# A change to a kernel

A Trainium2 kernel in raw Bass. Each change is traced through the code before it is run; then its result is given, and at the end why.

## The inputs

From the reference program:

~~~python
D_MODEL = 1024
BATCH = 1
SEQ = 512
DEPTH = 2
CHUNK = 64
N_MIXERS = 4
Q_BLOCK = 128
EPS = 1e-6
SUBLN_EPS = 1e-5
NEG = -1e30
N_BUCKETS = 32
MAX_DISTANCE = 128
N_ATT_HEADS = 8
DA_HEADS = N_ATT_HEADS
DA_DIM = D_MODEL // (2 * DA_HEADS)
DA_VDIM = 2 * DA_DIM
CONV_WIDTH = 31
SA_HEADS = N_ATT_HEADS
SA_DIM = D_MODEL // SA_HEADS
SA_LATENT = 256
IDX_HEADS = 8
IDX_DIM = 64
TOPK_MAX = 256
SA_QBLOCK = 64
SA_IN = D_MODEL + SA_LATENT + IDX_HEADS * IDX_DIM + IDX_DIM + IDX_HEADS
SG_CHUNK = 128
SG_WIDTH = 2 * D_MODEL
SG_GROUPS = 8
FFN_DIM = 2816
FFN_CONV = 3
kernel_name = "hybrid_streaming_interleaved_trunk"
~~~

The reference program's inputs, by name, type and shape:

~~~text
x: float32 [1, 512, 1024]
c: float32 [1, 1024]
rel_table: float32 [32, 8]
ada_w: float32 [2, 1024, 6144]
ada_b: float32 [2, 6144]
norm_g: float32 [2, 2, 1024]
final_g: float32 [1024]
da_w_in: float32 [1, 1024, 3072]
da_lam: float32 [1, 4, 64]
da_subln_g: float32 [1, 128]
da_w_out: float32 [1, 1024, 1024]
cv_w_pw1: float32 [1, 1024, 2048]
cv_b_pw1: float32 [1, 2048]
cv_w_dw: float32 [1, 31, 1024]
cv_b_dw: float32 [1, 1024]
cv_ln_g: float32 [1, 1024]
cv_ln_b: float32 [1, 1024]
cv_w_pw2: float32 [1, 1024, 1024]
cv_b_pw2: float32 [1, 1024]
sa_w_in: float32 [0, 1024, 1864]
sa_kv_g: float32 [0, 256]
sa_w_uk: float32 [0, 256, 8, 128]
sa_w_uv: float32 [0, 256, 8, 128]
sa_w_out: float32 [0, 1024, 1024]
sg_w_in: float32 [0, 1024, 4096]
sg_b_in: float32 [0, 4096]
sg_ln_g: float32 [0, 2048]
sg_ln_b: float32 [0, 2048]
sg_w_s: float32 [0, 8, 128, 128]
sg_b_s: float32 [0, 8, 128]
sg_w_out: float32 [0, 2048, 1024]
sg_b_out: float32 [0, 1024]
ff_w_up: float32 [2, 1024, 5632]
ff_w_dw: float32 [2, 3, 5632]
ff_b_dw: float32 [2, 5632]
ff_w_down: float32 [2, 2816, 1024]
~~~

## The kernel

This version passes the check below. Parts that the changes do not touch are left out, as marked.

~~~python
from contextlib import ExitStack
from math import exp
import numpy as np
import concourse.bass as bass
from concourse import mybir
F32 = mybir.dt.float32
F32R = mybir.dt.float32r
ALU = mybir.AluOpType
ACT = mybir.ActivationFunctionType
P = 128
D = 1024
S = 512
DK = D // P
HEADS = 8
HD = D // (2 * HEADS)
# ... lines 16 to 19 left out
TAPS = 31
# ... lines 21 to 30 left out
TRI = (0, 1, 3, 6, 10)
COPIES = 16
PARAMS = {}
PARAM_COLS = 0
# ... lines 35 to 37 left out
    PARAMS[_name] = PARAM_COLS
# ... lines 39 to 57 left out
LATE0 = 4 + 8 * HEADS
# ... lines 59 to 61 left out
MID = 5
LATE = 7
MID_CH, LATE_CH = 12, 12 + MID
SHIFT = (0, 24, 48, 72)
GATE = (16, 40, 64, 88)
HI_AT = (0, 2 * DK, 3 * DK, 5 * DK)
POOL_TAPS, PE_TAPS = 7, 4
# ... lines 69 to 73 left out
class Count:
# ... lines 75 to 80 left out
    def tick(self):
        self.n += 1
        return 1
    def now(self, back=0):
        v = self.start + self.n - back
        return v + self.i * self.step if self.step else v
# ... lines 87 to 90 left out
def trunk(nc, w_tiles, ada_w, params, x_in, consts, table, lam, scratch, out):
    with ExitStack() as ctx:
        cursor = [(nc.sbuf_base + 63) // 64 * 64]
        def at(name, shape, dtype, offset):
            return nc.alloc_sbuf_tensor_at(name, shape, dtype, offset=offset)
        offset_of = {}
# ... lines 97 to 101 left out
        def sem(name):
            return ctx.enter_context(nc.semaphore(name))
        x = sb("x", [P, DK, S])
        prm = sb("prm", [P, PARAM_COLS])
        mod = sb("mod", [P, 96])
# ... lines 107 to 111 left out
        ones = sb("ones", [P, P])
# ... lines 113 to 119 left out
        h_base = cursor[0]
        h_hi = sb("h_hi", [P, DK, S], F32R)
        h_lo = sb("h_lo", [P, DK, S], F32R)
        pad_g = sb("pad_g", [P, S + 2])
# ... lines 124 to 126 left out
        rms = sb("rms", [P, S])
# ... lines 128 to 140 left out
        bias = sb("bias", [P, HEADS, S])
# ... lines 142 to 148 left out
        acc = at("acc", [P, S], F32, offset_of["pad_g"])
        o_sq = at("o_sq", [P, S], F32, offset_of["pad_v"])
        tables = at("tables", [P, RELS_PAD + P], F32, o_base)
        onehot, mask = tables[0:N_BUCKETS, 0:RELS_PAD], tables[:, RELS_PAD:RELS_PAD + P]
        o_at = o_base + 4 * (RELS_PAD + P)
        v_even = at("v_even", [P, S], F32, offset_of["v_hi"])
        v_odd = at("v_odd", [P, S], F32, offset_of["v_lo"])
        tab = at("tab", [N_BUCKETS, P], F32, o_at)
        rel_rows = at("rel_rows", [P, RELS_PAD], F32, o_at + 4 * P)
        lam_t = at("lam_t", [P, 4, HD], F32, o_at + 4 * P + 4 * RELS_PAD)
        lam_p = at("lam_p", [P, 2, HD], F32, o_at + 4 * P + 4 * RELS_PAD + 16 * HD)
        first_sums = (acc[:], v_t[:], v_even[:], v_odd[:])
        piece_bytes = 4 * 2 * S
        homes_of_pieces = [offset_of["ada_buf"] + piece_bytes * n for n in range(2)]
        homes_of_pieces += [offset_of[t] + piece_bytes * (2 + n) for t in ("h_hi", "h_lo") for n in range(2)]
        homes_of_pieces += [qk_base + piece_bytes * n for n in range(4)]
        homes_of_pieces += [offset_of["z"] + piece_bytes * n for n in range(6)]
        ada_first = [at(f"ada_first{p}", [P, 2, S], F32, o) for p, o in enumerate(homes_of_pieces)]
        a_lo_at = offset_of["a_lo"]
# ... lines 168 to 174 stand in the diff
        acc_p = sb("acc_p", [P, 2, S])
        prod = sb("prod", [P, PRODS, S])
        sig = sb("sig", [P, S])
        diag = sb("diag", [P, 2, pe_taps_of(DK - 1), P])
        delta = sb("delta", [P, S])
        rstd = sb("rstd", [P, S])
        dev_sq = sb("dev_sq", [P, DK, S])
        assert cursor[0] <= end
        psum = ctx.enter_context(nc.psum_tensor("psum", [P, 8, S], F32))
        SC, PT, OB = 3, 5, 7
        FIRST_TURNS, FIRST_SQ, FIRST_SUM, FIRST_OUT, TABLE_AT = (4, 5), 4, 5, 3, 6
        WARM = 3
        def turn(n, m):
# ... lines 188 to 194 stand in the diff
        ada_first_landed = [sem(f"ada_first_landed{n}") for n in range(16)]
        lam_in, first_sum = sem("lam_in"), sem("first_sum")
# ... lines 197 to 201 left out
        pool_mean = sem("pool_mean")
        mask_done = sem("mask_done")
        lo_done = sem("lo_done")
        bias_ready = sem("bias_ready")
        pool_conv = sem("pool_conv")
# ... lines 207 to 214 stand in the diff
        pt_hi_done = sem("pt_hi_done")
        o_copied, o_squared, ms_read, o_inv = sem("o_copied"), sem("o_squared"), sem("ms_read"), sem("o_inv")
        pad_ready, silu_done, a_hi_done = sem("pad_ready"), sem("silu_done"), sem("a_hi_done")
# ... lines 218 to 225 stand in the diff
        o_done, ms_done, ysum_mm, dsq_mm = sem("o_done"), sem("ms_done"), sem("ysum_mm"), sem("dsq_mm")
        dve_step = sem("dve_step")
# ... lines 228 to 231 left out
        sc_read = sem("sc_read")
# ... lines 233 to 238 left out
        delta_ready = sem("delta_ready")
        taps_mm = sem("taps_mm")
        shift_ready, dev_ready, var_ready, ln_t = sem("shift_ready"), sem("dev_ready"), sem("var_ready"), sem("ln_t")
        def col(name, n=0):
            if isinstance(n, int):
                return prm[:, PARAMS[name] + n:PARAMS[name] + n + 1]
            return prm[:, bass.ds(n + PARAMS[name], 1)]
        def mcol(n):
            return mod[:, n:n + 1] if isinstance(n, int) else mod[:, bass.ds(n, 1)]
        def tile_of(t, n):
            return t[:, n, :] if isinstance(n, int) else t[:, bass.ds(n, 1), :].rearrange("p o s -> p (o s)")
        def f(t):
            return t.bitcast(F32)
        def lin(i, base, step):
            return base + step * i if isinstance(i, int) else i * step + base
        def piece(t, n):
            return t[n] if isinstance(n, int) else t[bass.ds(n, 1)].rearrange("o p n -> p (o n)")
        EPS5, NEG_LAM, SUB_G, EPS6, LSUM, LEXP, TABLE = 0, 1, 2, 3, 4, 6, 50
        GATE_COL = 40
        NM, SM, RS = 8, 16, 24
        def sm(n, k=1):
            return small[:, n:n + k]
        def slot_of(ph, i, l):
            pg = ph.per_group
            if ph is OUT and isinstance(i, int) and i == 1 and l < 2:
                return 2 + 3 * l
            return 3 * (l // pg) + l % pg
        def z_of(i, mp):
            w = P * (i + 1)
            at_ = 2 * P * TRI[i] + mp * w
            return z[:, at_:at_ + w]
# ... lines 270 to 284 left out
        def _(sp):
            sp.dma_start(prm[:], params).then_inc(params_in, 16)
# ... lines 287 to 320 left out
            sp.wait_ge(ada_mm, 1)
# ... lines 322 to 343 left out
            def load_late(i, q):
                sp.wait_ge(ada_used, lin(i, 2 * (4 * LATE_CH + q - 3), 16))
# ... lines 346 to 383 left out
        def _(pool):
            nc.gpsimd.memset(ones[:], 1.0).then_inc(ones_ready, 1)
            def lo_tile(ph, i, l):
# ... lines 387 to 389 left out
                nc.gpsimd.tensor_tensor(w_lo[:, slot, 0:k], w_raw[:, (ph.tile + l) % 2, 0:k],
                                        f(w_hi[:, slot, 0:k]), ALU.subtract).then_inc(lo_done, 1)
# ... lines 392 to 402 left out
            def bias_copy(g, par):
                nc.gpsimd.tensor_copy(tmps[par][:], tile_of(bias, g)).then_inc(bias_ready, 1)
# ... lines 405 to 418 left out
            with pool.Fori(0, 3) as it:
                for c in range(2):
                    for j in range(3):
                        lo_tile(HEAD_FROM_2, it, 3 * c + j)
                    pool.wait_ge(sc_read, lin(it, SC0 + 8 * (c + 1), 16))
# ... lines 424 to 441 left out
                conv_part(PW1.bodies - 1, c)
            for l in range(2, 4):
# ... lines 444 to 450 stand in the diff
            for ph in (UP1, DOWN1):
                with pool.Fori(0, ph.bodies) as i:
# ... lines 453 to 455 left out
        def _(act):
# ... lines 457 to 459 left out
            nc.scalar.activation(cact[:], prm[:, PARAMS["c"]:PARAMS["c"] + DK], ACT.Silu).then_inc(act_setup, 1)
            def split_tile(ph, i, l):
# ... lines 462 to 465 left out
                nc.scalar.activation(w_hi[:, slot, 0:k], w_raw[:, t % 2, 0:k], ACT.Copy).then_inc(hi_done, 1)
            def slots_free(ph, i, c):
                act.wait_ge(used, lin(i, ph.group + c - 1, 2))
            def split_group(ph, i, c):
                slots_free(ph, i, c)
                for j in range(ph.per_group):
# ... lines 472 to 482 stand in the diff
                    act.wait_ge(sq_added, m - 1)
# ... lines 484 to 496 stand in the diff
                nc.scalar.activation(h_hi[:, m], turn(n, m), ACT.Identity,
                                     bias=mod[:, SHIFT[n] + m:SHIFT[n] + m + 1]).then_inc(h_hi_ready, 1)
            def rel_rows_out():
                act.wait_ge(pt_done, 1)
                nc.scalar.activation(rel_rows[:, 0:S], psum[:, TABLE_AT], ACT.Copy).then_inc(pt_read, 1)
                act.wait_ge(pt_done, 2)
                nc.scalar.activation(rel_rows[:, S:RELS_PAD], psum[:, 2, 0:RELS_PAD - S], ACT.Copy)\
# ... lines 504 to 513 left out
                split_tile(HEAD, 0, l)
            act.wait_ge(dve_setup, 1)
            nc.scalar.activation(sm(LEXP, 2), sm(LSUM, 2), ACT.Exp).then_inc(ms_read, 1)
# ... lines 517 to 523 stand in the diff
                    hi_of_h(n, m)
                    if m == 2:
                        slots_free(then, 0, 1)
                    if m in (2, 4):
                        split_tile(then, 0, then.per_group + (m - 2) // 2)
            def qk_hi_of(it, c, par):
                act.wait_ge(q_done, lin(it, c + 1, 2))
                nc.scalar.activation(q_hi[:, par], psum[:, 0], ACT.Copy, scale=HD ** -0.5).then_inc(qk_hi, 1)
                act.wait_ge(k_done, lin(it, c + 1, 2))
                nc.scalar.activation(k_hi[:, par], psum[:, 1], ACT.Copy).then_inc(qk_hi, 1)
            qk_hi_of(0, 0, 0)
            split_tile(HEAD, 0, 5)
            def copy_v(it, c):
                act.wait_ge(used, lin(it, c + 1, 2))
                nc.scalar.activation(v_t[:], psum[:, 2], ACT.Copy).then_inc(v_copied, 1)
            def o_high(m):
                act.wait_ge(o_normed, m + 2)
                nc.scalar.activation(h_hi[:, m], o_t[:, m], ACT.Copy).then_inc(h_hi_ready, 1)
            def attend_act(it, c, splits, next_qk, highs=False):
                def exp_of(i, mp):
                    act.wait_ge(sc_read, lin(it, SC0 + 8 * c + 2 * i + mp + 1, 16))
# ... lines 545 to 547 left out
                    nc.scalar.activation(to, z_of(i, mp), ACT.Exp, bias=sm(NM + 2 * i + mp), scale=-1.0,
                                         accum_out=sm(SM + 2 * i + mp)).then_inc(exps, 1)
                def pt_hi_of(i):
                    act.wait_ge(pt_done, lin(it, PT0 + 5 * c + 2 + i, 10))
                    nc.scalar.activation(pt_hi[:, 0:i + 1, P * i:P * (i + 1)],
                                         psum[:, PT + (i + 1) % 2, 0:P * (i + 1)].rearrange("p (j q) -> p j q", q=P),
                                         ACT.Copy).then_inc(pt_hi_done, 1)
# ... lines 555 to 562 left out
                nc.scalar.activation(v_hi[:].rearrange("p j d -> p (j d)"), psum[:, PT],
                                     ACT.Copy).then_inc(v_hi_done, 1)
# ... lines 565 to 592 left out
                nc.scalar.activation(tile_of(o_t, lin(it, c, 2)), psum[:, OB], ACT.Copy).then_inc(o_copied, 1)
                act.wait_ge(o_normed, lin(it, c + 1, 2))
                nc.scalar.activation(o_sq[:], psum[:, OB], ACT.Square).then_inc(o_squared, 1)
# ... lines 596 to 601 left out
                nc.scalar.activation(o_sq[:], psum[:, OB], ACT.Ln, bias=sm(EPS5),
                                     scale=1.0 / (2 * HD)).then_inc(ms_read, 1)
                act.wait_ge(ms_read, lin(it, c + 2, 2))
                nc.scalar.activation(o_sq[:], o_sq[:], ACT.Exp, scale=-0.5).then_inc(o_inv, 1)
# ... lines 606 to 612 left out
            def squares(i, c, base, per_group):
                for j in range(per_group):
# ... lines 615 to 617 left out
                    nc.scalar.activation(tmps[n % 2][:], tile_of(x, lin(i, n, 2 * per_group)),
                                         ACT.Square).then_inc(sq_ready, 1)
            def residual_phase(ph, then, base, per_group):
# ... lines 621 to 625 left out
                else:
                    with act.Fori(0, ph.bodies - 1) as i:
                        for c in range(2):
                            squares(i, c, base, per_group)
# ... lines 630 to 636 stand in the diff
            def up_phase(ph, then, layer):
                def group(i, c, nxt):
                    w = [col("ff", lin(i, 8 * (FM * layer + c) + n, 16)) for n in range(8)]
                    m = lin(i, c, 2)
                    act.wait_ge(used, lin(i, ph.group + c + 1, 2))
                    if not (isinstance(i, int) and i == 0):
                        act.wait_ge(act_ready, lin(i, FM * layer + c - 1, 2))
                    nc.scalar.activation(taps_g[c], psum[:, 2 * c], ACT.Identity, bias=w[3],
                                         scale=w[2]).then_inc(pad_ready, 1)
                    nc.scalar.activation(taps_v[c], psum[:, 2 * c + 1], ACT.Identity, bias=w[7],
                                         scale=w[6]).then_inc(pad_ready, 1)
# ... lines 648 to 653 left out
                    nc.scalar.activation(tile_of(a_hi, m), psum[:, 2 * c], ACT.Copy).then_inc(a_hi_done, 1)
# ... lines 655 to 670 left out
            def conv_group(i, c, nxt, beside=()):
# ... lines 672 to 674 left out
                nc.scalar.activation(sig[:], psum[:, 2 * c + 1], ACT.Sigmoid,
                                     bias=col("b_pw1", lin(i, DK + c, 2))).then_inc(sig_ready, 1)
# ... lines 677 to 681 left out
                for n in range(pe_taps_of(t)):
                    nc.scalar.activation(diag[:, c, n], ident[:], ACT.Copy,
                                         scale=col("w_dw", lin(i, TAPS * c + POOL_TAPS + n, 2 * TAPS)))\
# ... lines 685 to 687 left out
                for n, bank in enumerate((ACC_A, ACC_B) if t < DK // 2 else (ACC_A,)):
                    tap = TAPS - 1 - n
                    nc.scalar.activation(psum[:, bank], u_pad[:, c, tap:tap + S], ACT.Copy,
                                         scale=col("w_dw", TAPS * t + tap)).then_inc(acc_started, 1)
                for n in range(POOL_TAPS):
# ... lines 693 to 696 left out
                    if n == 0:
                        nc.scalar.activation(prod[:, b % PRODS], u_pad[:, c, n:n + S], ACT.Identity,
                                             bias=col("b_dw", lin(i, c, 2)), scale=tap).then_inc(prod_ready, 1)
                    else:
                        nc.scalar.activation(prod[:, b % PRODS], u_pad[:, c, n:n + S], ACT.Copy,
                                             scale=tap).then_inc(prod_ready, 1)
# ... lines 703 to 710 left out
            def dev_square(n):
# ... lines 712 to 716 left out
                nc.scalar.activation(dev_sq[:, n], y[:, m], ACT.Square).then_inc(devsq_ready, 1)
            dev_square(0)
            conv_group(PW1.bodies - 1, 0, (PW2, 0, 0))
            for n in range(1, 4):
# ... lines 721 to 733 stand in the diff
                act.wait_ge(ln_t, m + 1)
                if m >= 2:
                    act.wait_ge(h_ready, 4 * DK + m - 1)
                nc.scalar.activation(at_, y[:, m], ACT.Silu, bias=col("ln_b", m)).then_inc(ln_silu, 1)
                act.wait_ge(ln_silu, m + 1)
                nc.scalar.activation(h_hi[:, m], at_, ACT.Copy).then_inc(h_hi_ready, 1)
# ... lines 740 to 745 left out
        def _(pe):
            def mm3(dst, slot, k, rhs_hi, rhs_lo, first, last):
                nc.tensor.matmul(dst, w_hi[:, slot, k], rhs_hi, start=first, stop=False)
# ... lines 749 to 752 left out
            def ada_product(bank, *totals, at_=0):
                for j in range(at_, at_ + 4):
                    for n, total in enumerate(totals):
                        last = nc.tensor.matmul(psum[:, bank, j:j + 1], total[:, P * (j - at_):P * (j - at_ + 1)], ones[:, 0:1],
                                                start=(n == 0), stop=(n == len(totals) - 1))
                last.then_inc(ada_mm, 1)
            def square_sum(n, last):
                first = DK * (n + 1) - last
                pe.wait_ge(sq_added, first)
# ... lines 762 to 766 left out
            def keep_warm(n):
                with pe.Fori(0, n):
                    nc.tensor.matmul(psum[:, WARM, 0:P], ones[:], ones[:], start=True, stop=True)
# ... lines 770 to 784 left out
            def first_product(ch):
# ... lines 786 to 789 left out
                last.then_inc(ada_mm, 1)
# ... lines 791 to 798 left out
            nc.tensor.matmul(psum[:, OB], ones[:], rms[:], start=True, stop=True).then_inc(first_sum, 1)
# ... lines 800 to 806 left out
            pe.wait_ge(sc_read, 2)
# ... lines 808 to 864 left out
            def attention_steps(it, c):
                def scores(i):
# ... lines 867 to 869 left out
                    for mp in range(2):
                        pe.wait_ge(sc_read, lin(it, SC0 + 8 * c + 2 * i + mp - 1, 16))
# ... lines 872 to 906 left out
                def mean_square():
                    pe.wait_ge(o_squared, lin(it, c + 1, 2))
                    nc.tensor.matmul(psum[:, OB], ones[:], o_sq[:], start=True, stop=True).then_inc(ms_done, 1)
# ... lines 910 to 927 left out
            for gap, steps in sorted(attention_steps(3, 1).items()):
                for step in steps if gap != 14 else ():
                    step()
                for c, k in chunks[gap]:
                    if (c, k) == (1, 0):
                        pe.wait_ge(sc_read, SC0 + 8 * HEADS)
# ... lines 934 to 962 left out
            def down(ph, layer):
                def group(i, c):
                    weights_ready(ph, i, c, 3)
                    n = 0
                    for j in range(3):
                        for k in range(DOWN_K[j]):
                            if isinstance(i, int) and i == 0 and c == 0:
# ... lines 970 to 974 left out
                    pe.wait_ge(act_ready, FM * (layer + 1) - 1 + c)
                    group(0, c)
# ... lines 977 to 983 stand in the diff
                ada_product(4, total[:])
            def up0_pair(i, c):
# ... lines 986 to 989 left out
            with pe.Fori(1, MID + 1) as i:
# ... lines 991 to 993 left out
            with pe.Fori(MID + 1, UP0.bodies) as i:
# ... lines 995 to 997 left out
            with pe.Fori(1, DOWN0.bodies) as i:
                for c in range(2):
                    pe.wait_ge(x_done, lin(i, DK + c - 1, 2))
# ... lines 1001 to 1010 stand in the diff
                pe.wait_ge(u_ready, t + 1)
                if t:
# ... lines 1013 to 1018 left out
            def shift_sum(m):
                pe.wait_ge(y_ready, m + 3)
                last = nc.tensor.matmul(psum[:, SHIFT_AT], ones[:], y[:, m], start=(m == 0),
# ... lines 1022 to 1024 left out
            def dev_sums(n):
# ... lines 1026 to 1030 left out
                if m >= SHIFT_TILES:
                    last = nc.tensor.matmul(psum[:, SUM_AT], ones[:], y[:, m], start=(n == 0), stop=(n == DK - 1))
                if n == DK - 1:
                    last.then_inc(ysum_mm, 1)
                pe.wait_ge(devsq_ready, n + 1)
                pe.wait_ge(shift_ready, 1)
                nc.tensor.matmul(psum[:, SQ_AT], ones[:], dev_sq[:, n], start=(n == 0),
                                 stop=(n == DK - 1)).then_inc(dsq_mm, 1)
            for t in range(DK):
# ... lines 1040 to 1042 left out
                if t == 1:
                    pe.wait_ge(sc_read, LATE0 + MID + 1)
# ... lines 1045 to 1047 left out
            pe.wait_ge(u_ready, DK - 1)
            for n in range(4):
                dev_sums(n)
# ... lines 1051 to 1060 stand in the diff
                for c in range(2):
                    pe.wait_ge(x_done, lin(i, 3 * DK + c - 1, 2))
                    group(i, c)
            square_sum(4, 1)
        @block.vector
        def _(dve):
            own = Count()
            V = nc.vector
            V.memset(sm(EPS5), SUBLN_EPS).then_inc(dve_step, own.tick())
            V.memset(sm(EPS6), EPS).then_inc(dve_step, own.tick())
            def lambda_sums():
                dve.wait_ge(lam_in, 16)
                dve.wait_ge(params_in, 16)
                V.tensor_tensor(lam_p[:], lam_t[:, 0:4:2], lam_t[:, 1:4:2], ALU.mult).then_inc(dve_step, own.tick())
                dve.wait_ge(dve_step, own.now())
                V.reduce_sum(sm(LSUM, 2), lam_p[:], mybir.AxisListType.X).then_inc(dve_setup, 1)
                V.tensor_scalar(sm(SUB_G), col("subln_g"), 1.0 - LAMBDA_INIT, None, ALU.mult).then_inc(o_normed, 1)
            def add_squares(n, buf):
                dve.wait_ge(sq_ready, n)
                V.tensor_tensor(rms[:], rms[:], tmps[buf][:], ALU.add).then_inc(sq_added, 1)
            dve.wait_ge(dve_step, own.now())
            def ada_part(buf, k, total, first_at):
                scalar = cact[:, k:k + 1]
                if k == 0:
                    V.tensor_scalar(total, buf, scalar, None, ALU.mult).then_inc(ada_used, 1)
                else:
                    dve.wait_ge(ada_used, first_at)
                    V.scalar_tensor_tensor(out=total, in0=buf, scalar=scalar, in1=total,
                                           op0=ALU.mult, op1=ALU.add).then_inc(ada_used, 1)
# ... lines 1090 to 1110 left out
            def first_out(half):
                def two(t, at_, step):
                    return t[:, at_:at_ + 2 * step].rearrange("p (a b) -> p a b", a=2)[:, :, 0:4]
                dve.wait_ge(ada_mm, 2 + half)
                V.tensor_tensor(two(mod, DK // 2 * half, DK), first_outs(half),
                                two(prm, PARAMS["ada_b"] + DK // 2 * half, DK), ALU.add).then_inc(sc_read, 1 if half else 2)
                if half:
                    dve.wait_ge(sc_read, 3)
                    dve.wait_ge(ada_mm, 4)
                    last = mod[:, DK + DK // 2:2 * DK]
                    V.tensor_tensor(last, last, psum[:, FIRST_SUM, FIRST_COL + 8:FIRST_COL + 12],
                                    ALU.add).then_inc(sc_read, 1)
            def first_gain(half):
                lo = DK // 2 * half
                dve.wait_ge(sc_read, 2 * (half + 1))
                g = PARAMS["norm_g"] + lo
                V.scalar_tensor_tensor(out=gain[:, 0, lo:lo + 4], in0=mod[:, DK + lo:DK + lo + 4], scalar=1.0,
                                       in1=prm[:, g:g + 4], op0=ALU.add, op1=ALU.mult).then_inc(dve_step, own.tick())
                dve.wait_ge(dve_step, own.now())
            def gain_of(n, lo, hi):
                s, g = SHIFT[n] + DK, PARAMS["norm_g"] + DK * n
                V.tensor_scalar(gain[:, n, lo:hi], mod[:, s + lo:s + hi], 1.0, None, ALU.add)\
                 .then_inc(dve_step, own.tick())
                dve.wait_ge(dve_step, own.now())
# ... lines 1135 to 1140 stand in the diff
                        if m >= (3 if n else 2):
                            dve.wait_ge(h_ready, HI_AT[n] + m - (2 if n else 1))
                        V.scalar_tensor_tensor(out=turn(n, m), in0=x[:, m], scalar=gain[:, n, m:m + 1],
# ... lines 1144 to 1150 stand in the diff
                                               scalar=mod[:, SHIFT[n] + m - 1:SHIFT[n] + m],
                                               in1=f(h_hi[:, m - 1]), op0=ALU.add, op1=ALU.subtract)\
                         .then_inc(h_ready, 1)
            first_squares()
            dve.wait_ge(act_setup, 1)
            first_chunk(0)
# ... lines 1157 to 1163 stand in the diff
            first_chunk(3)
            lambda_sums()
# ... lines 1166 to 1169 left out
            V.tensor_tensor(sm(NEG_LAM), sm(LEXP + 1), sm(LEXP), ALU.subtract).then_inc(dve_step, own.tick())
            dve.wait_ge(dve_step, own.now())
            V.tensor_scalar(sm(NEG_LAM), sm(NEG_LAM), -LAMBDA_INIT, None, ALU.add).then_inc(dve_step, own.tick())
# ... lines 1173 to 1179 stand in the diff
                for m in range(DK):
                    V.scalar_tensor_tensor(out=x[:, m], in0=x[:, m], scalar=col("final_g", m),
                                           in1=psum[:, OB], op0=ALU.mult, op1=ALU.mult).then_inc(t_ready, 1)
            def qk_lo_of(it, c, par):
                dve.wait_ge(qk_hi, lin(it, 2 * c + 1, 4))
                V.scalar_tensor_tensor(out=q_lo[:, par], in0=psum[:, 0], scalar=HD ** -0.5, in1=f(q_hi[:, par]),
                                       op0=ALU.mult, op1=ALU.subtract).then_inc(qk_lo, 1)
                dve.wait_ge(qk_hi, lin(it, 2 * c + 2, 4))
                V.tensor_tensor(k_lo[:, par], psum[:, 1], f(k_hi[:, par]), ALU.subtract).then_inc(qk_lo, 1)
            qk_lo_of(0, 0, 0)
            def logits(it, c, i):
# ... lines 1191 to 1193 left out
                V.memset(sm(GATE_COL + QT * (c % 2) + i), 0.0).then_inc(dve_step, own.tick())
                for mp in range(2):
                    w = P * (i + 1)
                    V.tensor_tensor_reduce(z_of(i, mp), psum[:, SC + mp, 0:w],
                                           tmps[c % 2][:, S - w:S], -1.0, HUGE, ALU.add, ALU.min,
                                           sm(NM + 2 * i + mp)).then_inc(sc_read, 1)
            def o_low(m):
                dve.wait_ge(h_hi_ready, DK + m + 1)
                V.tensor_tensor(h_lo[:, m], o_t[:, m], f(h_hi[:, m]), ALU.subtract).then_inc(h_ready, 1)
            def attend(it, c, next_qk, lows=False):
                def mix(i):
                    dve.wait_ge(exps, lin(it, 8 * c + 2 * i + 2, 16))
                    V.reciprocal(sm(RS + 2 * i, 2), sm(SM + 2 * i, 2)).then_inc(dve_step, own.tick())
                    dve.wait_ge(dve_step, own.now())
                    e1 = psum[:, OB, 0:P * (i + 1)]
                    V.tensor_scalar(e1, e1, sm(RS + 2 * i + 1), sm(NEG_LAM), ALU.mult, ALU.mult)\
                     .then_inc(dve_step, own.tick())
                    dve.wait_ge(dve_step, own.now())
                    V.scalar_tensor_tensor(out=z_of(i, 0), in0=z_of(i, 0), scalar=sm(RS + 2 * i), in1=e1,
                                           op0=ALU.mult, op1=ALU.add).then_inc(p_ready, 1)
                def pt_lo_of(i):
                    dve.wait_ge(pt_hi_done, lin(it, 4 * c + i + 1, 8))
                    cols = slice(P * i, P * (i + 1))
                    V.tensor_tensor(pt_lo[:, 0:i + 1, cols],
                                    psum[:, PT + (i + 1) % 2, 0:P * (i + 1)].rearrange("p (j q) -> p j q", q=P),
                                    f(pt_hi[:, 0:i + 1, cols]), ALU.subtract).then_inc(pt_read, 1)
# ... lines 1220 to 1231 left out
                V.tensor_tensor(v_lo[:].rearrange("p j d -> p (j d)"), psum[:, PT],
                                f(v_hi[:].rearrange("p j d -> p (j d)")), ALU.subtract).then_inc(pt_read, 1)
# ... lines 1234 to 1253 left out
                def rest_of_ada():
                    ada(3)
                    dve.wait_ge(ada_mm, lin(it, CH0 + c + 1, 2))
# ... lines 1257 to 1284 left out
            def clear_sum(n):
                dve.wait_ge(t_ready, DK * n)
                V.memset(rms[:], 0.0).then_inc(dve_step, own.tick())
                dve.wait_ge(dve_step, own.now())
# ... lines 1289 to 1293 left out
            def residual(i, c, ph, base, per_group, gate, last=False):
                dve.wait_ge(used, lin(i, ph.group + c + 1, 2))
                for j in range(per_group):
                    n = per_group * c + j
                    xt = tile_of(x, lin(i, n, 2 * per_group))
# ... lines 1299 to 1302 left out
            def ada_piece(buf, total, n, first_at):
                for kk in range(2):
                    ada_part(buf[:, kk], 2 * n + kk, total[:], first_at + (2 * n + kk))
# ... lines 1306 to 1309 left out
            def mid_out(n):
                dve.wait_ge(ada_mm, lin(n, MID_CH + 1, 1))
                c4 = lin(n, 4 * MID_CH, 4)
                to = mod[:, c4:c4 + 4] if isinstance(n, int) else mod[:, bass.ds(c4, 4)]
# ... lines 1314 to 1325 stand in the diff
                    g, v = taps_g[c], taps_v[c]
                    dve.wait_ge(pad_ready, lin(i, 2 * (FM * layer + c) + 1, 4))
                    V.scalar_tensor_tensor(out=g[:, 1:S], in0=psum[:, 2 * c, 0:S - 1], scalar=w[1], in1=g[:, 1:S],
                                           op0=ALU.mult, op1=ALU.add).then_inc(dve_step, own.tick())
                    dve.wait_ge(pad_ready, lin(i, 2 * (FM * layer + c) + 2, 4))
                    V.scalar_tensor_tensor(out=v[:, 1:S], in0=psum[:, 2 * c + 1, 0:S - 1], scalar=w[5],
                                           in1=v[:, 1:S], op0=ALU.mult, op1=ALU.add).then_inc(dve_step, own.tick())
                    dve.wait_ge(dve_step, own.now(back=1))
                    V.scalar_tensor_tensor(out=g[:, 2:S], in0=psum[:, 2 * c, 0:S - 2], scalar=w[0], in1=g[:, 2:S],
                                           op0=ALU.mult, op1=ALU.add).then_inc(conv_g, 1)
                    dve.wait_ge(dve_step, own.now())
# ... lines 1337 to 1345 left out
                if layer == 0:
# ... lines 1347 to 1360 left out
                    mid_out(MID - 1)
                    group(MID, 1)
                first = MID + 1 if layer == 0 else 0
                own.loop(4)
                with dve.Fori(first, FM // 2) as i:
                    own.body(i - first)
                    for c in range(2):
                        group(i, c)
                own.end_loop(FM // 2 - first)
# ... lines 1370 to 1376 left out
            def late_pieces(i, c):
                for q in range(4 * c, 4 * c + 4):
# ... lines 1379 to 1385 stand in the diff
                    last = isinstance(i, int) and i == DOWN0.bodies - 1 and c == 1
                    residual(i, c, DOWN0, DK, 1, GATE[1], last=last)
                    if not last:
                        late_pieces(i, c)
            with dve.Fori(0, DOWN0.bodies - 1) as i:
# ... lines 1391 to 1397 stand in the diff
            for m in range(DK):
                V.tensor_scalar(x[:, m], x[:, m], gated_bias[:, m:m + 1], None, ALU.add).then_inc(dve_step, own.tick())
# ... lines 1400 to 1402 left out
            def first_merge(t):
                dve.wait_ge(pool_conv, POOL_TAPS * (t + 1))
                dve.wait_ge(dve_step, own.now())
                V.tensor_tensor(y[:, t], psum[:, ACC_A], acc_p[:, t % 2], ALU.add).then_inc(dve_step, own.tick())
            def second_merge(t):
                dve.wait_ge(dve_step, own.now())
# ... lines 1409 to 1413 left out
            def conv(t):
# ... lines 1415 to 1423 left out
                if shifted:
                    dve.wait_ge(u_ready, t + 1)
                    V.scalar_tensor_tensor(out=psum[:, ACC_B], in0=u_pad[:, c, TAPS - 2:TAPS - 2 + S],
                                           scalar=w[TAPS - 2], in1=psum[:, SHIFT_AT], op0=ALU.mult,
                                           op1=ALU.subtract).then_inc(dve_step, own.tick())
                if shifted:
                    m = t - DK // 2
                    dve.wait_ge(y_ready, m + 3)
                    V.tensor_tensor(y[:, m], y[:, m], psum[:, SHIFT_AT], ALU.subtract).then_inc(dev_ready, 1)
                for n in range(TAPS - 3, POOL_TAPS + pe_taps_of(t) - 1, -1):
                    total = psum[:, ACC_A if n % 2 == 0 else ACC_B]
# ... lines 1435 to 1438 left out
                    else:
                        dve.wait_ge(dve_step, own.now(back=1))
                    V.scalar_tensor_tensor(out=total, in0=u_pad[:, c, n:n + S], scalar=w[n], in1=total,
                                           op0=ALU.mult, op1=ALU.add).then_inc(dve_step, own.tick())
# ... lines 1443 to 1454 left out
            V.tensor_scalar(delta[:], psum[:, SUM_AT], 1.0 / D, None, ALU.mult).then_inc(delta_ready, 1)
            dve.wait_ge(delta_ready, 1)
            V.tensor_tensor(rstd[:], delta[:], delta[:], ALU.mult).then_inc(dve_step, own.tick())
            dve.wait_ge(dsq_mm, DK)
# ... lines 1459 to 1472 stand in the diff
                if m:
                    dve.wait_ge(h_hi_ready, 4 * DK + m)
                    V.tensor_tensor(h_lo[:, m - 1], psum[:, SILU_AT + (m - 1) % 2], f(h_hi[:, m - 1]), ALU.subtract)\
# ... lines 1476 to 1502 left out
def kernel(**inputs):
# ... lines 1504 to 1512 left out
    def down_tiles(w):
        t = np.zeros((DK, 3, P, D), np.float32)
        whole = tiles(w, list(range(DK)))
        at = 0
# ... lines 1517 to 1548 left out
~~~

## The check

Each version is built for the chip and then run in the instruction-level simulator with its race detector on. The run must end, and the outputs must be finite and agree with the reference within bounds. A version can fail by a data race, a semaphore race, a deadlock, NaN or inf, wrong values, a read of memory that it has not written, or a refusal by the build. The simulator fills memory that was never written with NaN and refuses most reads of bytes that still belong to an earlier tile.

## Change 1, to the kernel above

~~~diff
--- before.py
+++ after.py
@@ -168,7 +168,8 @@
         ada_mid = at("ada_mid", [P, 2, 2, S], F32, a_lo_at + 4 * S * 2 * MID)
         acc_mid = at("acc_mid", [P, S], F32, a_lo_at + 4 * S * (2 * MID + 4))
         ada_late = at("ada_late", [P, 4, 2, S], F32, h_base)
-        acc_late = at("acc_late", [P, LATE, S], F32, h_base + 4 * 2 * S * 4)
+        acc_late = at("acc_late", [P, LATE - 1, S], F32, h_base + 4 * 2 * S * 4)
+        acc_last = at("acc_last", [P, S], F32, offset_of["pad_g"])
         cursor[0] = big
         u_pad = sb("u_pad", [P, 2, TAPS - 1 + S])
         y = sb("y", [P, DK, S])
@@ -188,7 +189,7 @@
             return psum[:, 4 + m % 3] if n else psum[:, FIRST_TURNS[m % 2]]
         ACC_B, ACC_A, TAPS_PE, SHIFT_AT = 4, 5, 6, 7
         SUM_AT, SQ_AT = 0, 1
-        DELTA_AT, RSTD_AT, SILU_AT = 4, 5, 6
+        RSTD_AT, SILU_AT = 5, 6
         params_in, consts_in = sem("params_in"), sem("consts_in")
         x_landed = [sem(f"x_landed{n}") for n in range(4)]
         raw_landed = [sem("raw_landed0"), sem("raw_landed1")]
@@ -207,8 +208,7 @@
         hi_done = sem("hi_done")
         act_setup = sem("act_setup")
         sq_ready = sem("sq_ready")
-        log_ready = sem("log_ready")
-        rms_ready = sem("rms_ready")
+        root_ready = sem("root_ready")
         h_hi_ready = sem("h_hi_ready")
         qk_hi, v_copied, v_hi_done = sem("qk_hi"), sem("v_copied"), sem("v_hi_done")
         exps = sem("exps")
@@ -218,8 +218,7 @@
         acc_started, merged = sem("acc_started"), sem("merged")
         sig_ready, prod_ready = sem("sig_ready"), sem("prod_ready")
         diag_ready = sem("diag_ready")
-        delta_copied = sem("delta_copied")
-        devsq_ready, ln_rstd, ln_silu = sem("devsq_ready"), sem("ln_rstd"), sem("ln_silu")
+        devsq_ready, ln_silu = sem("devsq_ready"), sem("ln_silu")
         used = sem("used")
         ada_mm = sem("ada_mm")
         q_done, k_done, sc_done, pt_done = sem("q_done"), sem("k_done"), sem("sc_done"), sem("pt_done")
@@ -444,7 +443,7 @@
                 lo_tile(PW2, 0, l)
             pool.wait_ge(delta_ready, 1)
             pool.wait_ge(dsq_mm, DK)
-            for m in range(DK // 2, DK):
+            for m in range(1, DK):
                 nc.gpsimd.tensor_tensor(y[:, m], y[:, m], delta[:], ALU.subtract).then_inc(pool_mean, 1)
             for l in range(4):
                 lo_tile(PW2, 1, l)
@@ -472,11 +471,9 @@
                     split_tile(ph, i, ph.per_group * c + j)
             def load_table(function):
                 nc.scalar.activation(sm(TABLE), ones[:, 0:1], function)
-            def inverse_rms(n):
+            def root_mean_square(n):
                 act.wait_ge(sq_added, DK * (n + 1))
-                nc.scalar.activation(rms[:], psum[:, OB], ACT.Ln, bias=sm(EPS6), scale=1.0 / D).then_inc(log_ready, 1)
-                act.wait_ge(log_ready, n + 1 if n < 3 else n + 2)
-                nc.scalar.activation(psum[:, OB], rms[:], ACT.Exp, scale=-0.5).then_inc(rms_ready, 1)
+                nc.scalar.activation(rms[:], psum[:, OB], ACT.Sqrt, bias=sm(EPS6), scale=1.0 / D).then_inc(root_ready, 1)
             for m in range(DK):
                 act.wait_ge(x_landed[m // 2], 16)
                 if m >= 3:
@@ -484,13 +481,12 @@
                 nc.scalar.activation(tmps[m % 2][:] if m else psum[:, FIRST_SQ], x[:, m], ACT.Square)\
                   .then_inc(sq_ready, 1)
             act.wait_ge(ones_ready, 1)
-            load_table(ACT.Ln)
+            load_table(ACT.Sqrt)
             split_tile(HEAD, 0, 0)
             act.wait_ge(first_sum, 1)
             act.wait_ge(dve_step, 2)
-            nc.scalar.activation(rms[:], psum[:, OB], ACT.Ln, bias=sm(EPS6), scale=1.0 / D).then_inc(log_ready, 1)
-            act.wait_ge(log_ready, 1)
-            nc.scalar.activation(psum[:, OB], rms[:], ACT.Exp, scale=-0.5).then_inc(rms_ready, 1)
+            nc.scalar.activation(rms[:], psum[:, OB], ACT.Sqrt, bias=sm(EPS6), scale=1.0 / D).then_inc(root_ready, 1)
+            nc.scalar.activation(sm(TABLE + 1), ones[:, 0:1], ACT.Exp)
             split_tile(HEAD, 0, 1)
             def hi_of_h(n, m):
                 act.wait_ge(t_ready, 8 * n + m + 1)
@@ -517,7 +513,7 @@
             for m in range(DK // 2, DK):
                 hi_of_h(0, m)
             def norm_act(n, then=None):
-                inverse_rms(n)
+                root_mean_square(n)
                 if n == 4:
                     return
                 for m in range(DK):
@@ -630,7 +626,7 @@
                             split_group(ph, i + 1, c)
                 for c in range(2):
                     if c:
-                        load_table(ACT.Ln)
+                        load_table(ACT.Sqrt)
                     squares(ph.bodies - 1, c, base, per_group)
                     if then and c == 0:
                         split_group(then, 0, 0)
@@ -721,13 +717,9 @@
                 dev_square(n)
             conv_group(PW1.bodies - 1, 1, (PW2, 0, 1), [lambda n=n: dev_square(n) for n in range(4, DK - 1)])
             dev_square(DK - 1)
-            load_table(ACT.Ln)
-            act.wait_ge(delta_ready, 1)
-            nc.scalar.activation(psum[:, DELTA_AT], delta[:], ACT.Copy).then_inc(delta_copied, 1)
+            load_table(ACT.Sqrt)
             act.wait_ge(var_ready, 1)
-            nc.scalar.activation(rstd[:], rstd[:], ACT.Ln, bias=sm(EPS6)).then_inc(log_ready, 1)
-            act.wait_ge(log_ready, 4)
-            nc.scalar.activation(psum[:, RSTD_AT], rstd[:], ACT.Exp, scale=-0.5).then_inc(ln_rstd, 1)
+            nc.scalar.activation(rstd[:], rstd[:], ACT.Sqrt, bias=sm(EPS6)).then_inc(root_ready, 1)
             load_table(ACT.Silu)
             for m in range(DK):
                 at_ = psum[:, SILU_AT + m % 2]
@@ -977,7 +969,7 @@
                 return group
             pairs(OUT, None, x_done, 0, 2)
             square_sum(1, 2)
-            keep_warm(18)
+            keep_warm(12)
             def late_ada(total, first, n):
                 pe.wait_ge(ada_used, lin(n, 8 * (first + 1), 8))
                 pe.wait_ge(sc_read, lin(n, LATE0 + first - MID_CH, 1))
@@ -1001,10 +993,10 @@
                     group(i, c)
             def last_ada(q):
                 pe.wait_ge(ada_used, 8 * (LATE_CH + q + 1))
-                ada_product(WARM, acc_late[:, q], at_=4 * q)
+                ada_product(WARM, acc_late[:, q] if q < LATE - 1 else acc_last[:], at_=4 * q)
             last_ada(0)
             square_sum(2, 1)
-            for q in range(1, LATE):
+            for q in range(1, LATE - 1):
                 last_ada(q)
             def pe_taps(t):
                 pe.wait_ge(diag_ready, sum(pe_taps_of(n) for n in range(t + 1)))
@@ -1051,10 +1043,12 @@
             pe_taps(DK - 1)
             for n in range(4, DK):
                 dev_sums(n)
-            keep_warm(24)
+            last_ada(LATE - 1)
+            keep_warm(13)
+            pe.wait_ge(sc_read, LATE0 + MID + 2)
             pairs(PW2, 4 * DK, x_done, 2 * DK, 2)
             square_sum(3, 2)
-            keep_warm(18)
+            keep_warm(12)
             pairs(UP1, 5 * DK, act_ready, FM, 1)
             group = down(DOWN1, 1)
             with pe.Fori(1, DOWN1.bodies) as i:
@@ -1135,6 +1129,10 @@
                 V.tensor_tensor(gain[:, n, lo:hi], gain[:, n, lo:hi], prm[:, g + lo:g + hi], ALU.mult)\
                  .then_inc(dve_step, own.tick())
                 dve.wait_ge(dve_step, own.now())
+            def inverse(count):
+                dve.wait_ge(root_ready, count)
+                V.reciprocal(psum[:, OB], rms[:]).then_inc(dve_step, own.tick())
+                dve.wait_ge(dve_step, own.now())
             def norm_tiles(n, lo, hi):
                 for m in range(lo, hi + 1):
                     if m < hi:
@@ -1144,7 +1142,7 @@
                                                in1=psum[:, OB],
                                                op0=ALU.mult, op1=ALU.mult).then_inc(t_ready, 1)
                     if m > lo:
-                        if n == 2 and m <= LATE:
+                        if n == 2 and m < LATE:
                             dve.wait_ge(ada_mm, LATE_CH + m)
                         dve.wait_ge(h_hi_ready, HI_AT[n] + m)
                         V.scalar_tensor_tensor(out=h_lo[:, m - 1], in0=turn(n, m - 1),
@@ -1157,7 +1155,7 @@
             first_chunk(1)
             first_out(0)
             first_gain(0)
-            dve.wait_ge(rms_ready, 1)
+            inverse(1)
             norm_tiles(0, 0, DK // 2)
             dve.wait_ge(h_ready, DK // 2)
             first_chunk(2)
@@ -1173,7 +1171,7 @@
             def norm(n):
                 if n < 4:
                     gain_of(n, 0, DK)
-                dve.wait_ge(rms_ready, n + 1)
+                inverse(n + 1 if n < 3 else n + 2)
                 if n < 4:
                     norm_tiles(n, 0, DK)
                     return
@@ -1314,12 +1312,12 @@
                 b4 = lin(n, PARAMS["ada_b"] + 4 * MID_CH, 4)
                 ab = prm[:, b4:b4 + 4] if isinstance(n, int) else prm[:, bass.ds(b4, 4)]
                 V.tensor_tensor(to, psum[:, 4, 0:4], ab, ALU.add).then_inc(sc_read, 1)
-            def late_out():
-                dve.wait_ge(ada_mm, LATE_CH + LATE)
-                first, b = 4 * LATE_CH, PARAMS["ada_b"] + 4 * LATE_CH
-                V.tensor_tensor(mod[:, first:first + 4 * LATE], psum[:, WARM, 0:4 * LATE], prm[:, b:b + 4 * LATE],
+            def late_out(lo, hi):
+                dve.wait_ge(ada_mm, LATE_CH + hi)
+                first, b = 4 * LATE_CH + 4 * lo, PARAMS["ada_b"] + 4 * LATE_CH + 4 * lo
+                V.tensor_tensor(mod[:, first:first + 4 * (hi - lo)], psum[:, WARM, 4 * lo:4 * hi], prm[:, b:b + 4 * (hi - lo)],
                                 ALU.add).then_inc(sc_read, 1)
-                dve.wait_ge(sc_read, LATE0 + MID + 1)
+                dve.wait_ge(sc_read, LATE0 + MID + (1 if hi < LATE else 2))
             def up(layer):
                 def group(i, c):
                     w = [col("ff", lin(i, 8 * (FM * layer + c) + n, 16)) for n in range(8)]
@@ -1379,7 +1377,8 @@
                     dve.wait_ge(ada_late_landed[q % 4], lin(i, 16 * (c + 1), 32))
                     for kk in range(2):
                         k = 2 * (q % 4) + kk
-                        ada_part(ada_late[:, q % 4, kk], k, tile_of(acc_late, lin(i, c, 2)),
+                        total = acc_last[:] if isinstance(i, int) else tile_of(acc_late, lin(i, c, 2))
+                        ada_part(ada_late[:, q % 4, kk], k, total,
                                  lin(i, 8 * (LATE_CH + c) + k, 16))
             def down0(i):
                 for c in range(2):
@@ -1391,7 +1390,7 @@
                 down0(i)
             down0(DOWN0.bodies - 1)
             norm(2)
-            late_out()
+            late_out(0, LATE - 1)
             V.tensor_tensor(gated_bias[:], mod[:, GATE[2]:GATE[2] + DK],
                             prm[:, PARAMS["b_pw2"]:PARAMS["b_pw2"] + DK], ALU.mult).then_inc(dve_step, own.tick())
             dve.wait_ge(dve_step, own.now())
@@ -1459,14 +1458,14 @@
             dve.wait_ge(dve_step, own.now())
             V.scalar_tensor_tensor(out=rstd[:], in0=psum[:, SQ_AT], scalar=1.0 / D, in1=rstd[:],
                                    op0=ALU.mult, op1=ALU.subtract).then_inc(var_ready, 1)
-            dve.wait_ge(delta_copied, 1)
-            for m in range(DK // 2):
-                V.tensor_tensor(y[:, m], y[:, m], psum[:, DELTA_AT], ALU.subtract).then_inc(dve_step, own.tick())
-            dve.wait_ge(ln_rstd, 1)
+            V.tensor_tensor(y[:, 0], y[:, 0], delta[:], ALU.subtract).then_inc(dve_step, own.tick())
+            late_out(LATE - 1, LATE)
+            dve.wait_ge(root_ready, 4)
+            V.reciprocal(psum[:, RSTD_AT], rstd[:]).then_inc(dve_step, own.tick())
             dve.wait_ge(dve_step, own.now())
             for m in range(DK + 1):
-                if m >= DK // 2:
-                    dve.wait_ge(pool_mean, min(m, DK - 1) - DK // 2 + 1)
+                if m:
+                    dve.wait_ge(pool_mean, min(m, DK - 1))
                 if m < DK:
                     V.scalar_tensor_tensor(out=y[:, m], in0=y[:, m], scalar=col("ln_g", m), in1=psum[:, RSTD_AT],
                                            op0=ALU.mult, op1=ALU.mult).then_inc(ln_t, 1)
~~~

### Trace

1. Hunks in order.
- `acc_late` shrinks to 6 rows; new `acc_last` [P, S] at `offset_of["pad_g"]`.
- `DELTA_AT` is dropped; `RSTD_AT` = 5 and `SILU_AT` = 6 stay.
- `log_ready`, `rms_ready`, `delta_copied` and `ln_rstd` go; `root_ready` comes in.
- Pool subtracts `delta` from `y[:, 1..7]`.
- ACT does one Sqrt into `rms` in place of Ln and Exp; the first norm also writes `sm(TABLE + 1)`. Table loads change.
- ACT layer-norm tail: Sqrt in place on `rstd`, with no copy of `delta`.
- PE: `keep_warm` counts 18→12, 24→13, 18→12. `last_ada(6)` moves behind the last `dev_sums`, followed by `keep_warm(13)` and a new wait on `sc_read`. Bank `WARM` = 3.
- DVE: `inverse` (reciprocal of `rms` into bank `OB` = 7); the `ada_mm` wait in norm 2 becomes `m < LATE`; `late_out(lo, hi)` is split 0..6 and 6..7; `late_pieces` picks `acc_last`; the layer-norm tail is reordered.

2. `acc_last` index. `late_pieces` uses `acc_last` when `i` is an int. The register loop has i = 0..2, so `lin(i, c, 2)` gives rows 0..5, which fits 6 rows. The int call is i = 3, c = 0 (c = 1 is `last`), formerly row 6. Every k = 0..7 goes to `acc_last`, and k = 0 is a plain multiply that writes it. Its bytes are initialised, and `last_ada(6)` reads `acc_last[:]`.

3. Does norm 2 overwrite an accumulator too early? `acc_late` starts at h_base + 16384, the start of `h_lo`. The write of `h_lo[:, m - 1]` falls on row m - 1. For m = 1..6 it waits for `ada_mm` ≥ 17 + m, the product of row m - 1. At m = 7 it covers the old row 6, now unused. PE issues `last_ada(1..5)` before the conv, so count 23 is reachable with six products. No cycle here.

4. Is `pad_g` free from DOWN0 to the late product? The up phase fills its taps there or nearby (the definition of `taps_g` is left out). DVE is the writer of `acc_last` and follows its own UP0 groups. UP1 ACT writes wait on `used` from PE matmuls issued after `last_ada(6)`. The printed conv and layer-norm buffers are `u_pad`, `y`, `acc_p`, `prod`, `sig`, `diag`, `delta`, `rstd` and `dev_sq`, which are placed from `big`. Nothing printed collides.

5. `inverse`. ACT waits `sq_added`, reads bank 7, writes `rms` and increments `root_ready`. DVE waits, reads `rms` and writes bank 7 in fp32, which is legal for VectorE. Counts: first norm 1, n = 1 gives 2, n = 2 gives 3, layer norm 4, n = 3 gives 5, n = 4 gives 6. `inverse(n + 1 if n < 3 else n + 2)` asks for 2, 3, 5 and 6. The tile ops follow a wait on `own.now()`. These agree.

6. `sm(TABLE + 1)` is column 51 of `small`. The width of `small` is left out, so that cannot be settled. The other printed columns end at 50.

7. Layer-norm tail. Pool waits `delta_ready` and `dsq_mm` = 8, so PE's reads of `y` are over, and the ACT squares that fed them are too. It increments `pool_mean` for m = 1..7. DVE at m waits for min(m, 7), so y[1] needs 1 and y[7] needs 7. DVE handles y[0] itself and later waits on `own.now()`. `rstd` goes through `var_ready`, the Sqrt, `root_ready` ≥ 4, and a reciprocal into bank 5. All ordered.

8. Late product on bank 3. `last_ada(6)` writes `psum[:, 3, 24:28]` with `at_=24` and then increments `ada_mm` to 17 + 7 = 24. Is bank 3 free at that point? PW1 c = 1 used banks 2 and 3. Their reads precede `u_ready`, and PE waits for `u_ready` ≥ t + 1 with t = 7 in `pe_taps(7)`. The first six products were consumed by `late_out(0, 6)`, with `sc_read` = LATE0 + MID + 1, which PE awaits at t = 1. Free.

9. Who reads columns 24:28, and when may they be overwritten? The reader is DVE in `late_out(6, 7)`: `dve.wait_ge(ada_mm, LATE_CH + hi)` (24), then `tensor_tensor(mod[:, 92:96], psum[:, WARM, 24:28], ...)` incrementing `sc_read` to LATE0 + MID + 2. PE's next lines after the product are:
`keep_warm(13)`
`pe.wait_ge(sc_read, LATE0 + MID + 2)`
The loop in `keep_warm` issues `nc.tensor.matmul(psum[:, WARM, 0:P], ones[:], ones[:], start=True, stop=True)`, that is bank 3, columns 0..127, 13 times. Columns 24..27 lie inside. Does any wait stand between the product and the first warm matmul? None: the `sc_read` wait stands behind all thirteen. `keep_warm` itself is printed whole and contains none.

10. Does something else order DVE's read before the warm matmuls? The read needs `ada_mm` = 24, raised only when the product completes, with PE already free to run on. DVE's read signals only `sc_read`, which PE tests later. The read and the warm writes are unordered in both directions. The Trainium skill's PSUM page says that a TensorE write and a VectorE read on one bank and quadrant at once is a collision, and that the bank must be guarded by semaphore. Here even the addresses overlap.

11. Likely timing. After `dsq_mm` DVE still does a 512-column variance op and the y[0] subtraction before `late_out`, while PE goes straight to four short products and the warm loop. So columns 24..27 probably hold 128.0, the product of ones with ones, when DVE reads them, and `mod[:, 92:96]`, the upper half of the gate at 88, would be wrong too. The value fault is a consequence of the same missing order.

12. The other `keep_warm` calls: 12 after `square_sum(1, 2)` and 12 after `square_sum(3, 2)`. The second comes after the PE wait and PW2, so `late_out(6, 7)` is over. The first precedes the late products in bank 3. Neither adds a hazard.

13. Deadlock check: DVE waits for `ada_mm` 24, PE reaches it after `dsq_mm` = 8, whose inputs are ACT squares already issued, and PE's `sc_read` wait is met by DVE's read. No cycle.

14. Weighing. The arithmetic, counts and aliasing close. The missing order on bank 3 between thirteen warm matmuls and DVE's read of columns 24:28 holds on every schedule. The race detector should report it before any comparison of outputs, with wrong gate values as the second form. Forecast: a data race in PSUM bank 3.

Verdict before the run: it fails with a data race (chance of passing: 4 in 100).

### Result

The version failed with a data race.

~~~text
PsumBankConflict: PSUM bank conflict (core 0): DVE READ(psum) and the earlier PE WRITE(psum) both use PSUM bank 3, partitions 0-31, and nothing orders them: the earlier instruction is PE instruction #3386 and engine DVE is only synchronized with PE instructions through #3379.
Prior Instruction I-4921 :  PE Matmult out=[dt.float32@psum_set+1536:[[4096, 128], [1, 128]]] in=[dt.float32@ones_57_set:[[128, 128], [1, 128]], dt.float32@ones_57_set:[[128, 128], [1, 128]]] start_tensor_calc=True stop_tensor_calc=True tile_size=(128, 128) tile_position=(0, 0) 
Current Instruction I-7420 : DVE TensorTensor wait:S[ada_mm]>=24 out=[dt.float32@mod_51_set+92:[[96, 128], [1, 4]]] in=[dt.float32@psum_set+1560:[[4096, 128], [1, 4]], dt.float32@prm_50_set+100:[[793, 128], [1, 4]]] op=AluOpType.add  update:S[sc_read]++1
~~~

## Why change 1 failed

Another version passed the same check. Against the failing version (the hunks that bear on the fault; 3 others are left out):

~~~diff
--- before.py
+++ after.py
@@ -189,7 +189,7 @@
             return psum[:, 4 + m % 3] if n else psum[:, FIRST_TURNS[m % 2]]
         ACC_B, ACC_A, TAPS_PE, SHIFT_AT = 4, 5, 6, 7
         SUM_AT, SQ_AT = 0, 1
-        RSTD_AT, SILU_AT = 5, 6
+        LAST_OUT, RSTD_AT, SILU_AT = 4, 5, 6
         params_in, consts_in = sem("params_in"), sem("consts_in")
         x_landed = [sem(f"x_landed{n}") for n in range(4)]
         raw_landed = [sem("raw_landed0"), sem("raw_landed1")]
@@ -993,7 +993,10 @@
                     group(i, c)
             def last_ada(q):
                 pe.wait_ge(ada_used, 8 * (LATE_CH + q + 1))
-                ada_product(WARM, acc_late[:, q] if q < LATE - 1 else acc_last[:], at_=4 * q)
+                if q < LATE - 1:
+                    ada_product(WARM, acc_late[:, q], at_=4 * q)
+                else:
+                    ada_product(LAST_OUT, acc_last[:])
             last_ada(0)
             square_sum(2, 1)
             for q in range(1, LATE - 1):
@@ -1045,7 +1048,6 @@
                 dev_sums(n)
             last_ada(LATE - 1)
             keep_warm(13)
-            pe.wait_ge(sc_read, LATE0 + MID + 2)
             pairs(PW2, 4 * DK, x_done, 2 * DK, 2)
             square_sum(3, 2)
             keep_warm(12)
@@ -1312,10 +1314,10 @@
                 b4 = lin(n, PARAMS["ada_b"] + 4 * MID_CH, 4)
                 ab = prm[:, b4:b4 + 4] if isinstance(n, int) else prm[:, bass.ds(b4, 4)]
                 V.tensor_tensor(to, psum[:, 4, 0:4], ab, ALU.add).then_inc(sc_read, 1)
-            def late_out(lo, hi):
+            def late_out(lo, hi, sums):
                 dve.wait_ge(ada_mm, LATE_CH + hi)
                 first, b = 4 * LATE_CH + 4 * lo, PARAMS["ada_b"] + 4 * LATE_CH + 4 * lo
-                V.tensor_tensor(mod[:, first:first + 4 * (hi - lo)], psum[:, WARM, 4 * lo:4 * hi], prm[:, b:b + 4 * (hi - lo)],
+                V.tensor_tensor(mod[:, first:first + 4 * (hi - lo)], sums, prm[:, b:b + 4 * (hi - lo)],
                                 ALU.add).then_inc(sc_read, 1)
                 dve.wait_ge(sc_read, LATE0 + MID + (1 if hi < LATE else 2))
             def up(layer):
@@ -1390,7 +1392,7 @@
                 down0(i)
             down0(DOWN0.bodies - 1)
             norm(2)
-            late_out(0, LATE - 1)
+            late_out(0, LATE - 1, psum[:, WARM, 0:4 * (LATE - 1)])
             V.tensor_tensor(gated_bias[:], mod[:, GATE[2]:GATE[2] + DK],
                             prm[:, PARAMS["b_pw2"]:PARAMS["b_pw2"] + DK], ALU.mult).then_inc(dve_step, own.tick())
             dve.wait_ge(dve_step, own.now())
@@ -1459,7 +1461,7 @@
             V.scalar_tensor_tensor(out=rstd[:], in0=psum[:, SQ_AT], scalar=1.0 / D, in1=rstd[:],
                                    op0=ALU.mult, op1=ALU.subtract).then_inc(var_ready, 1)
             V.tensor_tensor(y[:, 0], y[:, 0], delta[:], ALU.subtract).then_inc(dve_step, own.tick())
-            late_out(LATE - 1, LATE)
+            late_out(LATE - 1, LATE, psum[:, LAST_OUT, 0:4])
             dve.wait_ge(root_ready, 4)
             V.reciprocal(psum[:, RSTD_AT], rstd[:]).then_inc(dve_step, own.tick())
             dve.wait_ge(dve_step, own.now())
~~~

The PE queue runs `last_ada(LATE - 1)`, then `keep_warm(13)`, and only then `pe.wait_ge(sc_read, LATE0 + MID + 2)`. The product puts four sums in `psum[:, WARM, 24:28]` and raises `ada_mm` to 24. The warm matmuls then write `psum[:, WARM, 0:P]`, columns 0 to 127 of bank 3. DVE's `late_out(LATE - 1, LATE)` waits only for `ada_mm` 24, so nothing orders its read with those writes.

The message names this pair. I-4921 writes 128 columns from psum+1536, which is bank 3 (3 × 512). I-7420 reads 4 columns from psum+1560, column 24, into mod+92.

Before the change all seven products were read by one `late_out()`, and PE waited for `sc_read` LATE0 + MID + 1 at `t == 1`, before its later warm loop.

The repair sends the last product to `LAST_OUT`, bank 4, and passes that bank to `late_out`, so the warm loop has no reader in bank 3. The dropped wait had guarded only bank 3. This is a cure.

The deciding rule, in the message and on the Trainium skill's PSUM page, is order per bank and quadrant. On a chip that page gives `PSUM_COLLISION` with wrong read data if the accesses coincide; if the warm write lands first, the gate sums are overwritten. Neither was run on a chip.

The trace in hindsight. Steps 9 and 10 decided it: the thirteen warm matmuls cover columns 24 to 27, and the `sc_read` wait stands behind them. Recounted: 17 + 7 = 24 for `ada_mm`, 4 × 17 + 24 = 92 for `mod`, columns 0 to 127 for the warm write; all agree with the message. Step 11's overwritten gate values remain likely, not run. Step 6 rested on the left-out width of `small`; the run got past that write without a message about it, and no printed hunk of the repair touches it, but the width itself is not printed. Step 4 rested partly on the left-out `taps_g`; the repair still uses `acc_last`, and no printed hunk moves it from `pad_g`.

When a product is moved later in a PE queue that also issues dummy warm-up matmuls, check that the first warm matmul into that PSUM bank is ordered behind the product's reader, or that the product has another bank.
